# A change to a kernel

A Trainium2 kernel in raw Bass. Each change is traced through the code before it is run; then its result is given, and at the end why.

## The inputs

From the reference program:

~~~python
D_MODEL = 1024
BATCH = 1
SEQ = 256
DEPTH = 2
N_MIXERS = 2
N_META = 16
D_FF = 2816
CONV_WIDTH = 3
HEAD_DIM = 64
V_DIM = 2 * HEAD_DIM
N_HEADS = D_MODEL // (2 * HEAD_DIM)
ROT_DIM = HEAD_DIM // 4
ROPE_THETA = 500000.0
Q_BLOCK = 128
FRONT_PAD = Q_BLOCK - N_META
N_CONV_LAYERS = (DEPTH + N_MIXERS - 1) // N_MIXERS
N_ATTN_LAYERS = DEPTH // N_MIXERS
NORM_EPS = 1e-6
SUBLN_EPS = 1e-5
NEG_INF = -1e30
DEPTH_2 = 1
HEAD_DIM_2 = 128
DSA_HEADS = 4
MOBA_HEADS = 4
IDX_HEADS = 8
IDX_DIM = 64
DSA_TOPK_MAX = 256
MOBA_BLOCK = 256
MOBA_TOPK = 3
D_FF_2 = -(-8 * D_MODEL // 768) * 256
ROPE_THETA_2 = 10000.0
EPS = 1e-6
NEG = -1e30
DSA_Q_BLOCK = 128
MOBA_Q_BLOCK = 32
DSA_W = DSA_HEADS * HEAD_DIM_2
MOBA_W = MOBA_HEADS * HEAD_DIM_2
IN_SIZES = (DSA_W, DSA_W, DSA_W, IDX_HEADS * IDX_DIM, IDX_DIM, IDX_HEADS,
            MOBA_W, MOBA_W, MOBA_W, D_MODEL, D_MODEL)
IN_W = sum(IN_SIZES)
N_MOD = 6
_drawn_inputs = setup_inputs
def setup_inputs(seed=0):
    out = dict(first_inputs(seed))
    for name, value in second_inputs(seed + 1).items():
        if name != "x":
            out[name + "_2"] = value
    return out
def setup_inputs(seed=0):
    import zlib
    import numpy as np
    out = dict(_drawn_inputs(seed))
    spreads = {}
    factors = {'attn_subln_g': 4.648,
     'ln_ffn2': 3.121,
     'b_mod_2': 3.16,
     'g_mix_norm_2': 8.0,
     'g_ffn_norm_2': 6.875,
     'g_q_dsa_2': 8.0,
     'g_k_dsa_2': 8.0,
     'g_q_moba_2': 8.0,
     'g_k_moba_2': 8.0}
    for name, (base, spread) in spreads.items():
        noise = np.random.default_rng([zlib.crc32(name.encode()), seed]).standard_normal(out[name].shape)
        drawn = base * np.exp(spread * noise) if base else spread * noise
        out[name] = __import__('jax').numpy.asarray(drawn.astype(out[name].dtype))
    for name, factor in factors.items():
        out[name] = (out[name] * factor).astype(out[name].dtype)
    return out
~~~

## The kernel

This version passes the check below. Parts that the changes do not touch are left out, as marked.

~~~python
import math
from contextlib import ExitStack
import numpy as np
import concourse.bass as bass
from concourse import mybir
F32, F32R, BF16 = mybir.dt.float32, mybir.dt.float32r, mybir.dt.bfloat16
ACT = mybir.ActivationFunctionType
ALU = mybir.AluOpType
AX = mybir.AxisListType
P = 128
D = 1024
KT = D // P
SEQ, META = 256, 16
# ... lines 14 to 16 left out
UNIT = 2048
RING = 4
GROUP = 4
# ... lines 20 to 22 left out
EPS, SUBLN_EPS = 1e-6, 1e-5
HEADS1, HEADS2, IDX_HEADS = 8, 4, 8
TOPK = min(256, SEQ // 4)
IDX_SCALE = (IDX_HEADS ** -0.5) * (64 ** -0.5)
MOD_UNITS = 24
MOD_PARTS = 4
MOD_PER = MOD_UNITS // MOD_PARTS
COPIED = 5
PITCH = 320
V_LN = 0
# ... lines 33 to 35 left out
V_GFFN = V_GMIX + 8
V_GQK = V_GFFN + 8
# ... lines 38 to 40 left out
V_ALL = V_LAM + 4
C_ONES, C_IDENT, C_ROT1, C_ROT2, C_ROTI, C_COS1, C_SIN1, C_MASK = 0, 128, 256, 384, 512, 640, 912, 1184
# ... lines 43 to 48 stand in the diff
        self.cols = SEQ + 2 if name == "gate_up" and plan["u"] > N_SHIFTED else tokens
        self.u0, self.t0 = plan["u"], plan["t"]
# ... lines 51 to 61 left out
        done = self.t0
# ... lines 63 to 68 stand in the diff
                last = n % 2 == 1
            if last:
                done += 8 if k_outer else GROUP
                plan["used"].append(("tile_done", done))
            else:
                plan["mid"] += 1
# ... lines 75 to 80 stand in the diff
def build(nc, w_units, mod_units, x_in, vectors, constants, tables2, out):
    ctx = ExitStack()
    with ctx:
        def sb(name, shape, dt=F32):
            return ctx.enter_context(nc.sbuf_tensor(name, shape, dt))
        def sem(name):
            return ctx.enter_context(nc.semaphore(name))
        plan = {"u": 0, "t": 0, "quad": False, "mid": 0, "used": [], "tails": 0, "after_tail": True}
        stages = {}
        def stage(name, key, units, tiles, tokens, k_outer, quad=False):
            stages[key] = Stage(plan, name, units, tiles, tokens, k_outer, quad,
                                tail=k_outer and key not in ("br_dsa", "br_moba"))
        for layer in range(2):
# ... lines 94 to 100 left out
            else:
                stage("qkv", "qkv", 12, 24, TOK, False, True)
# ... lines 103 to 109 stand in the diff
        stage("gate_up", ("up", 4), 22, 44, SEQ, False)
# ... lines 111 to 129 left out
        def at(name, offset, shape, dt=F32):
            return nc.alloc_sbuf_tensor_at(name, shape, dt, offset=arena_at + offset)
# ... lines 132 to 144 left out
        KB = 1024
        qkv2 = {n: at(n, i * 4 * KB, [P, 4, SEQ]) for i, n in enumerate(("q_a", "k_a"))}
        v_a = at("v_a", 8 * KB, [P, 2, HEADS2, P])
# ... lines 148 to 158 stand in the diff
        z_hi = at("z_hi", 16 * KB, [P, 8, SEQ], F32R)
        z_lo = at("z_lo", 24 * KB, [P, 8, SEQ], F32R)
        raw = sb("raw_weights", [P, RING, UNIT])
        w_hi = sb("w_hi", [P, RING, UNIT], F32R)
        w_lo = sb("w_lo", [P, RING, UNIT], F32R)
# ... lines 164 to 168 left out
        x_hi = nc.alloc_sbuf_tensor_at("x_hi", [P, KT, PITCH], F32R, offset=x_at)
        x_lo = nc.alloc_sbuf_tensor_at("x_lo", [P, KT, PITCH], F32R, offset=x_at + x_bytes)
# ... lines 171 to 189 left out
        vec = sb("vec", [P, V_ALL])
# ... lines 191 to 197 stand in the diff
        con = sb("con", [P, C_KEPT])
# ... lines 199 to 203 left out
        ones, ident, rot2, rot_i = (con[:, c * P:c * P + P] for c in range(4))
        rot1, cos1, sin1 = tab1[:, 0:P], tab1[:, P:P + TOK], tab1[:, P + TOK:P + 2 * TOK]
        ps = ctx.enter_context(nc.psum_tensor("ps", [P, 8, 512], F32))
        raw_loaded = [sem(f"raw_loaded{i}") for i in range(RING)]
# ... lines 208 to 210 left out
        S = {n: sem(n) for n in (
# ... lines 212 to 215 left out
            "silu_c_ready", "mod_first", "mod_used", "mod_psum", "mod_evicted", "lam_in", "lam_sums", "lam_exp",
# ... lines 217 to 222 stand in the diff
            def __init__(self):
                self.n = {}
            def up(self, name, k=1):
                self.n[name] = self.n.get(name, 0) + k
                return self.n[name]
# ... lines 228 to 234 stand in the diff
            return (st.t0 + 7) % 8
# ... lines 236 to 241 left out
        def _(sp):
            sp.dma_start(vec[:, :], vectors).then_inc(vectors_loaded, 16)
# ... lines 244 to 274 left out
        def _(pe):
# ... lines 276 to 284 left out
            def wait_bank(st, t, shift=0):
                n = st.evicted(t - (3 if st.quad else 7))
                if t < st.t0 + 8:
                    if st.after_tail:
                        return
# ... lines 290 to 297 stand in the diff
                    pe.wait_ge(S["lo_ready"], u + 1 + 4 * i)
                    for kk in range(4):
                        k = 4 * half + kk
                        hi_first = x_base is not None and k == 0 and st.u0 > 0
# ... lines 302 to 308 stand in the diff
                                hi_passes(ps[:, st.bank(t), 0:st.cols], u % RING, m * P, xs[0][:, 0, 0:st.cols])
                        if x_base is not None:
# ... lines 311 to 321 stand in the diff
                                    bank_busy(m)
# ... lines 323 to 329 left out
                    if half == 0:
                        ins.then_inc(S["weights_used"], 1)
# ... lines 332 to 456 left out
            def bank7_free():
                for name, n in (("v_stored", c.now("turned")), ("rotation_read", c.now("rotated")),
                                ("head_std", c.now("head_sums")), ("act_in_ready", I0["qkv"] + c.now("head_spread"))):
                    if n:
                        pe.wait_ge(S[name], n)
# ... lines 462 to 464 left out
                pe.wait_ge(S["tile_evicted"], qkv.evicted(qkv.t0 + GROUP * (V_GROUP[g] + 1)))
# ... lines 466 to 476 left out
                pe.wait_ge(S["tile_evicted"], qkv.evicted(qkv.t0 + GROUP * (QK_GROUP[g] + 1)))
# ... lines 478 to 511 left out
            def head_sums(squares, bank, columns=range(8), last=7):
                for n in columns:
                    ins = pe.matmul(ps[:, bank, n:n + 1], squares[:, n // 2, (n % 2) * P:(n % 2) * P + P], ones[:, 0:1],
                                    start=True, stop=True)
                if columns[-1] == last:
                    ins.then_inc(S["head_sums"], 1)
                    c.up("head_sums")
            def head_spread(heads, banks):
                pe.wait_ge(S["head_columns"], c.now("head_sums"))
                for h, bank in zip(heads, (b for b in banks for _ in range(2))):
                    for half in range(2):
                        n = 2 * h + half
                        ins = pe.matmul(ps[:, bank, (n % 4) * P:(n % 4) * P + P],
                                        head_col[:, 8 + n:9 + n].broadcast_to([P, P]), ident, start=True, stop=True)
                ins.then_inc(S["head_spread"], 1)
                c.up("head_spread")
# ... lines 528 to 576 left out
                pe.wait_ge(S["tile_evicted"], attn_out.evicted(attn_out.t0))
# ... lines 578 to 644 left out
            def small_group():
                u = w_in.u0
                pe.wait_ge(S["lo_ready"], u + 1)
                for k in range(KT):
# ... lines 649 to 656 left out
                    if 1 <= k < 7:
# ... lines 658 to 665 stand in the diff
                pe.wait_ge(S["tile_evicted"], w_in.evicted(w_in.t0 + GROUP))
                pe.matmul(ps[:, 3, 0:SEQ], rot_i, ki[:, :], start=True, stop=True)
# ... lines 668 to 674 stand in the diff
                c.up("rotated")
            def rotate_qi(r):
                pe.wait_ge(S["tile_evicted"], w_in.evicted(w_in.t0 + GROUP * 2))
                rotate(rot_i, qi, r)
            def idx_scores(r):
                qt, heads = ((0, range(8)), (1, range(4)), (1, range(4, 8)))[r]
                n = P * (qt + 1)
                pe.wait_ge(S["roped"], 3)
                if r:
                    pe.wait_ge(S["idx_relu"], r)
                for b, i in enumerate(heads):
                    rows = slice(64 * (i % 2), 64 * (i % 2) + 64)
                    col = b // 2 * n
# ... lines 688 to 716 stand in the diff
                for comp in range(2):
                    head = 2 * pair + comp
                    pe.matmul(ps[:, 4 + comp, 0:n], q[:, head, P * qt:P * qt + P], k[:, head, 0:n],
                              start=True, stop=False)
                    ins = pe.matmul(ps[:, 4 + comp, 0 if which == 0 else n - P:n], ident_b[:, :], bias,
                                    start=False, stop=True)
                ins.then_inc(S["scored"], 1)
                c.up("scored")
            def turn_p2(s):
                n = s % 2 + 1
                pe.wait_ge(S["weights_ready"], c.up("weights_ready"))
                pe.wait_ge(S["pT_ready"], c.now("p_turned"))
                for comp in range(2):
                    for kt in range(n):
                        col = (comp * n + kt) * P
                        ins = pe.transpose(ps[:, 6, col:col + P], pair_b[:, comp, kt * P:(kt + 1) * P], ident)
                ins.then_inc(S["p_turned"], 1)
                c.up("p_turned")
            def values2(s):
                which, pair, n = s // 4, s // 2 % 2, s % 2 + 1
                v = (v_a, v_b)[which]
                bank7_free()
                pe.wait_ge(S["v_stored"], 6 + 2 * which + n)
                pe.wait_ge(S["pT_ready"], 16 + s + 1)
                for comp in range(2):
                    for kt in range(n):
                        ins = pe.matmul(ps[:, 7, comp * P:comp * P + P], v[:, kt, 2 * pair + comp, :],
# ... lines 744 to 779 stand in the diff
                4: [lambda: scores2(6), lambda: turn_p2(5)], 5: [lambda: values2(5)],
# ... lines 781 to 790 left out
        def _(dve):
# ... lines 792 to 819 left out
            def low_half():
                low_piece(2 if quarters[0] % 2 == 0 else 1)
            def bcast(row, T, n=2):
                return row[:, 0:T].unsqueeze(1).broadcast_to([P, n, T])
# ... lines 824 to 832 left out
                dve.tensor_tensor(gate, ps[:, b:b + 2, 0:C], bcast(rstd, C), ALU.mult).then_inc(S["tile_evicted"], 2)
                dve.wait_ge(S["tile_done"], t + 4 + 8 * i)
                dve.tensor_tensor(up, ps[:, b + 2:b + 4, 0:C], bcast(rstd, C), ALU.mult).then_inc(S["tile_evicted"], 2)
                dve.wait_ge(S["tile_evicted"], st.evicted(t + 4) + 8 * i)
# ... lines 837 to 1008 left out
            def ln(layer, which):
                at_col = V_LN + 8 * (6 * layer + which)
# ... lines 1011 to 1016 stand in the diff
            dve.tensor_scalar(g_out[:, 48:49], vec[:, V_SUB:V_SUB + 1], 1.0 - LAMBDA_INIT, None, ALU.mult)
            dve.tensor_tensor(lam[:, 0:2], vec[:, V_LAM:V_LAM + 4:2], vec[:, V_LAM + 1:V_LAM + 4:2], ALU.mult)
            dve.wait_ge(h_loaded, 16)
            update_and_prepare(TOK, 0, None, ln(0, 0), None, False, stages["up", 0], update=False,
                               between={5: lambda: split_to(1)})
# ... lines 1022 to 1037 left out
            for g in range(6):
# ... lines 1039 to 1045 left out
                                          ALU.mult).then_inc(S["tile_evicted"], 2)
                    dve.wait_ge(S["tile_evicted"], conv.evicted(t + 4))
# ... lines 1048 to 1061 left out
                else:
# ... lines 1063 to 1069 left out
                                          ALU.mult).then_inc(S["tile_evicted"], 2)
                        dve.wait_ge(S["tile_evicted"], conv.evicted(t + 2 + 2 * q))
                        dve.tensor_tensor(dst[:, :, :], dst[:, :, :], f[:, k:k + 2, :], ALU.mult)\
                           .then_inc(S["act_in_ready"], 1)
                    for q, src in enumerate((pair_a, pair_b)):
                        k = 4 * (g - 4) + 2 * q
                        dve.wait_ge(S["a_hi_ready"], E0["conv_in"] + 2 * (g - 4) + q + 1)
                        dve.tensor_tensor(a_lo[:, k:k + 2, 0:TOK], src[:, :, :], a_hi[:, k:k + 2, 0:TOK].bitcast(F32),
                                          ALU.subtract).then_inc(S["a_ready"], 2)
# ... lines 1079 to 1087 left out
            qkv = stages["qkv"]
# ... lines 1089 to 1095 stand in the diff
                    if scaled:
                        ins = dve.tensor_tensor(dst[:, m:m + 2, :], ps[:, b:b + 2, 0:T], bcast(rstd, T), ALU.mult)
                    else:
# ... lines 1099 to 1111 stand in the diff
                col = small[:, s % 4, :]
                dve.wait_ge(S["probs_ready"], 2 * s + 2)
# ... lines 1114 to 1117 left out
            def combine(s):
                n = META + P * (s % 2 + 1)
                col = factors()
# ... lines 1121 to 1131 left out
                dve.tensor_tensor(turned, ps[:, bank, 0:TOK], sin1, ALU.mult).then_inc(S["rotation_read"], 1)
                dve.tensor_tensor(x, x, cos1, ALU.mult).then_inc(S["vec_chain"], 1)
# ... lines 1134 to 1136 left out
            def head_roots(first=0, last=7):
                dve.wait_ge(S["head_std"], c.up("head_std"))
                dve.reciprocal(head_col[:, 8 + first:9 + last], head_col[:, first:last + 1]).then_inc(S["head_columns"], 1)
# ... lines 1140 to 1261 left out
                dve.tensor_tensor(x, x, cos, ALU.mult).then_inc(S["vec_chain"], 1)
                dve.wait_ge(S["rotation_read"], c.up("rotation_read"))
                dve.wait_ge(S["vec_chain"], c.up("vec_chain"))
                dve.tensor_tensor(x, x, dst, ALU.add).then_inc(S["roped"], 1)
# ... lines 1266 to 1280 left out
            def take_best(qt, times):
                x = score[:, qt, 0:P * (qt + 1)]
                for _ in range(times):
                    chain(dve.max(top8[:, :], x))
                    chain(dve.match_replace(x, top8[:, :], x, TAKEN))
            def select(qt):
                n = P * (qt + 1)
                x = score[:, qt, 0:n]
# ... lines 1289 to 1302 stand in the diff
                dve.wait_ge(S["p_turned"], c.now("p_turned"))
# ... lines 1304 to 1306 left out
                ins.then_inc(S["weights_ready"], 1)
# ... lines 1308 to 1330 stand in the diff
            dve.wait_ge(S["tile_done"], w_in.t0 + 4)
            dve.tensor_copy(ki[:, :], ps[:, 0, 0:SEQ])
            dve.tensor_copy(wi_T[:, :], ps[:, 1, 0:SEQ]).then_inc(S["tile_evicted"], 4)
            dve.wait_ge(S["tile_evicted"], w_in.evicted(w_in.t0 + 4))
# ... lines 1335 to 1340 stand in the diff
            low_half()
# ... lines 1342 to 1348 stand in the diff
            low_half()
# ... lines 1350 to 1391 stand in the diff
            peak2(4)
# ... lines 1393 to 1418 left out
                                  ALU.mult).then_inc(S["tile_evicted"], 2)
# ... lines 1420 to 1426 left out
                                      ALU.mult).then_inc(S["tile_evicted"], 2)
                if 1 <= n < 5:
                    m = 2 * (n - 1)
                    dve.wait_ge(S["tile_evicted"], moba.evicted(moba.t0 + m + 2))
# ... lines 1431 to 1449 left out
        def _(act):
# ... lines 1451 to 1477 left out
                act.wait_ge(S["tile_evicted"], st.evicted(t + 2) + 8 * i)
# ... lines 1479 to 1579 left out
            def soften(n, scale):
                s = c.now("scored")
                c.up("scored")
                col = small[:, s % 4, :]
                act.wait_ge(S["max_ready"], s + 1)
                if s:
# ... lines 1586 to 1594 stand in the diff
                act.activation(pT1[:, 0:w, :], ps[:, 6, 0:w * P].rearrange("p (w n) -> p w n", w=w), ACT.Copy)\
                   .then_inc(S["pT_ready"], 1)
            def store_o(s):
                head, cols = s // 2, slice(P * (s % 2), P * (s % 2) + P)
                act.wait_ge(S["pv_done"], s + 1)
                act.activation(o1[:, head, cols], ps[:, 6, 3 * P:4 * P], ACT.Copy).then_inc(S["o_evicted"], 1)
                if s == 8:
                    act.wait_ge(S["head_sums"], 1)
                act.activation(f[:, head % 4, cols], ps[:, 6, 3 * P:4 * P], ACT.Square).then_inc(S["head_sq"], 1)
# ... lines 1604 to 1619 left out
            def split():
                split_to(nxt[0] + 1)
# ... lines 1622 to 1694 left out
# ... lines 1695 to 1708 stand in the diff
                    act.wait_ge(S["idx_used"], 1)
# ... lines 1710 to 1720 stand in the diff
                act.activation(pT2[:, 0:w, :], ps[:, 6, 0:w * P].rearrange("p (w n) -> p w n", w=w), ACT.Copy)\
                   .then_inc(S["pT_ready"], 1)
            def store_o2(s):
                head = 4 * (s // 4) + 2 * (s // 2 % 2)
                cols = slice(P * (s % 2), P * (s % 2) + P)
                act.wait_ge(S["pv_done"], 16 + s + 1)
                act.activation(f[:, head:head + 2, cols], ps[:, 7, 0:2 * P].rearrange("p (a n) -> p a n", a=2), ACT.Copy)\
                   .then_inc(S["o_evicted"], 1)
            def branch_hi(which):
                heads = slice(4 * which, 4 * which + 4)
                act.wait_ge(S["o_evicted"], 16 + 4 * which + 4)
# ... lines 1732 to 1751 stand in the diff
# ... lines 1752 to 1755 left out
            store_p2(1)
# ... lines 1757 to 1774 stand in the diff
            exps2(5)
# ... lines 1776 to 1789 left out
# ... lines 1790 to 1796 stand in the diff
            split_to(end_of(dsa) + 3)
            split_to(end_of(moba) + 3)
            for m in range(0, 8, 2):
                act.wait_ge(S["act_in_ready"], I0["br"] + m // 2 + 1)
                act.activation(z_hi[:, m:m + 2, :], gates[:, m:m + 2, :], ACT.Copy).then_inc(S["a_hi_ready"], 1)
            up4 = stages["up", 4]
            act.wait_ge(S["mod_evicted"], MOD_PARTS)
# ... lines 1804 to 1829 left out
        half = dim // 2
        inv = (f32(theta) ** (-np.arange(0, dim, 2, dtype=f32) / f32(dim))).astype(f32)
        ang = (np.arange(tokens, dtype=f32)[None, :] * inv[:, None]).astype(f32)
        cos, sin = np.ones((P, tokens), f32), np.zeros((P, tokens), f32)
# ... lines 1834 to 1902 left out
~~~

## The check

Each version is built for the chip and then run in the instruction-level simulator with its race detector on. The run must end, and the outputs must be finite and agree with the reference within bounds. A version can fail by a data race, a semaphore race, a deadlock, NaN or inf, wrong values, a read of memory that it has not written, or a refusal by the build. The simulator fills memory that was never written with NaN and refuses most reads of bytes that still belong to an earlier tile.

## Change 1, to the kernel above

~~~diff
--- before.py
+++ after.py
@@ -43,6 +43,7 @@
 C_ALL = C_MASK + TOK
 C_KEPT = 4 * P
 N_SHIFTED = 190
+FIRST_ROW, ROW_GROUPS = 3, 6
 class Stage:
     def __init__(self, plan, name, units, tiles, tokens, k_outer, quad_banks=False, tail=False):
         self.name, self.units, self.tiles, self.T = name, units, tiles, tokens
@@ -63,6 +64,13 @@
         for n in range(units):
             if k_outer:
                 last = n == units - 1
+            elif name == "w_in" and FIRST_ROW <= n < FIRST_ROW + 2 * ROW_GROUPS:
+                if (n - FIRST_ROW) % 2 == 1:
+                    plan["used"].append(("rows_done", n - FIRST_ROW + 1))
+                else:
+                    plan["mid"] += 1
+                    plan["used"].append(("weights_used", plan["mid"]))
+                continue
             elif name == "w_in":
                 last = n % 2 == 0
             else:
@@ -75,6 +83,10 @@
                 plan["used"].append(("weights_used", plan["mid"]))
     def evicted(self, t):
         return t - self.e_shift
+    def tile(self, g):
+        if self.name != "w_in":
+            return self.t0 + GROUP * g
+        return self.t0 + GROUP * (g + 1 if g == 0 else g + 1 - ROW_GROUPS)
     def bank(self, t):
         first = 2 * GROUP if self.name == "w_in" else GROUP
         return (t - self.t0) % 4 if self.quad and t >= self.t0 + first else t % 8
@@ -103,7 +115,7 @@
                 stage("proj", "attn_out", 4, 8, SEQ, True)
                 stage("gate_up", ("up", 3), 22, 44, SEQ, False)
                 stage("down", ("down", 3), 11, 8, SEQ, True)
-        stage("w_in", "w_in", 23, 48, SEQ, False, True)
+        stage("w_in", "w_in", 23, 24, SEQ, False, True)
         stage("proj", "br_dsa", 2, 8, SEQ, True)
         stage("proj", "br_moba", 2, 8, SEQ, True)
         stage("proj", "w_out", 4, 8, SEQ, True)
@@ -148,11 +160,14 @@
         qkv2["q_b"] = at("q_b", 16 * KB, [P, 4, SEQ])
         qkv2["k_b"] = at("k_b", 20 * KB, [P, 4, SEQ])
         v_b = at("v_b", 24 * KB, [P, 2, HEADS2, P])
-        v2_T = at("v2_T", 12 * KB, [P, 4, SEQ])
+        row_k = at("row_k", 12 * KB, [P, 2, HEADS2, P])
         qi = at("qi", 28 * KB, [P, 4, SEQ])
         gates = at("gates", 32 * KB, [P, 16, SEQ])
+        row_tab = at("row_tab", 40 * KB, [P, 4, 2, 2, P])
         work1 = at("work1", 48 * KB, [P, 4, SEQ])
         work2 = at("work2", 52 * KB, [P, 4, SEQ])
+        row_parts = at("row_parts", 48 * KB, [P, 2, HEADS2, P])
+        row_out = at("row_out", 52 * KB, [P, 2, HEADS2, P])
         tab = at("tab", 56 * KB, [P, 4, SEQ])
         o2_hi = at("o2_hi", 0, [P, 8, SEQ], F32R)
         o2_lo = at("o2_lo", 8 * KB, [P, 8, SEQ], F32R)
@@ -191,7 +206,9 @@
         g_out = sb("g_out", [P, 49])
         gain2 = sb("gain2", [P, 16])
         silu_c = sb("silu_c", [P, KT])
-        eps = sb("eps", [P, 3])
+        eps = sb("eps", [P, 4])
+        q_col = sb("q_col", [P, 2, 8])
+        row_sum = sb("row_sum", [P, 8])
         small = sb("small", [P, 4, 8])
         lam = sb("lam", [P, 8])
         head_col = sb("head_col", [P, 16])
@@ -217,6 +234,8 @@
             "turned", "v_stored", "rotated", "rotation_read", "normed_heads", "roped", "qk_ready",
             "head_sq", "head_sums", "head_std",
             "scored", "max_ready", "probs_ready", "weights_ready", "p_turned", "pT_ready", "pv_done", "o_evicted",
+            "rows_done", "row_sums", "row_scaled", "row_products", "row_roped", "rows_turned", "rows_stored",
+            "tab_scaled", "tab_turned", "tab_stored",
             "idx_scored", "idx_relu", "idx_used", "sel_ready", "gate_ready",
             "vec_chain")}
         class Count:
@@ -228,7 +247,8 @@
             def now(self, name):
                 return self.n.get(name, 0)
         QK_GROUP, V_GROUP = (0, 2, 3, 5), (1, 4)
-        V_GROUP2 = (1, 4)
+        ROW_BANKS = ((0, 1), (2, 3))
+        ROW_V, ROW_QK = (0, 3), (1, 2, 4, 5)
         def end_of(st):
             return st.u0 + st.units
         def side_bank(st):
@@ -290,8 +310,20 @@
                     if st.first_fresh:
                         n = st.evicted(st.t0)
                 elif st.name == "w_in" and t < st.t0 + 3 * GROUP:
-                    n = st.evicted(st.t0 + GROUP)
+                    m = t - st.t0 - 2 * GROUP
+                    rows_free(ROW_GROUPS - 2 + m // 2, m % 2)
+                    return
                 pe.wait_ge(S["tile_evicted"], n + shift)
+            def rows_free(j, qt):
+                if j in ROW_V:
+                    pe.wait_ge(S["v_stored"], 6 + 2 * ROW_V.index(j) + qt + 1)
+                    return
+                n = ROW_QK.index(j)
+                if n % 2 == 0:
+                    pe.wait_ge(S["row_sums"], 2 * n + qt + 1)
+                    pe.wait_ge(S["row_products"], 2 * n + qt + 1)
+                else:
+                    pe.wait_ge(S["row_scaled"], n - 1 + qt + 1)
             def group(st, g, xs, i=0, x_base=None, bank_busy=None, between=None):
                 for half in range(2):
                     u = st.u0 + 2 * g + half + (1 if st.name == "w_in" else 0)
@@ -302,7 +334,7 @@
                         if hi_first:
                             pe.wait_ge(S["x_hi_ready"], x_base + 1)
                             for m in range(GROUP):
-                                t = st.t0 + GROUP * g + m + (4 if st.name == "w_in" else 0)
+                                t = st.tile(g) + m
                                 wait_bank(st, t, 8 * i)
                                 if bank_busy is not None:
                                     bank_busy(m)
@@ -311,11 +343,11 @@
                             pe.wait_ge(S["x_ready"], x_base + k + 1)
                         if hi_first:
                             for m in range(GROUP):
-                                t = st.t0 + GROUP * g + m + (4 if st.name == "w_in" else 0)
+                                t = st.tile(g) + m
                                 pe.matmul(ps[:, st.bank(t), 0:st.cols], w_hi[:, u % RING, m * P:m * P + P],
                                           xs[1][:, 0, 0:st.cols], start=False, stop=False)
                         for m in range(0 if not hi_first else GROUP, GROUP):
-                            t = st.t0 + GROUP * g + m + (4 if st.name == "w_in" else 0)
+                            t = st.tile(g) + m
                             if k == 0:
                                 wait_bank(st, t, 8 * i)
                                 if bank_busy is not None:
@@ -658,8 +690,8 @@
                         mod_sums(3, 2, range(2 * k - 2, 2 * k))
             def bank7_free():
                 for name, n in (("v_stored", c.now("turned")), ("rotation_read", c.now("rotated")),
-                                ("head_std", c.now("head_sums")), ("normed_heads", c.now("head_spread") - 4),
-                                ("o_evicted", c.now("pv_done"))):
+                                ("head_std", c.now("head_sums")), ("tab_stored", c.now("tab_turned")),
+                                ("rows_stored", c.now("rows_turned")), ("o_evicted", c.now("pv_done"))):
                     if n:
                         pe.wait_ge(S[name], n)
             def key_and_weights():
@@ -668,7 +700,8 @@
                 for qt in range(2):
                     ins = pe.transpose(ps[:, 3, SEQ + qt * P:SEQ + (qt + 1) * P], wi_T[:, qt * P:(qt + 1) * P], ident)
                 ins.then_inc(S["rotated"], 1)
-                c.up("rotated")
+                ki_rotated.append(c.up("rotated"))
+            ki_rotated = []
             def rotate(matrix, src, r):
                 bank7_free()
                 pe.matmul(ps[:, 7, :], matrix, src[:, 2 * r:2 * r + 2, :], start=True, stop=True).then_inc(S["rotated"], 1)
@@ -688,29 +721,55 @@
                     ins = pe.matmul(ps[:, 4 + i % 2, col:col + n],
                                     qi[rows, i // 2, P * qt:P * qt + P], ki[rows, 0:n], start=True, stop=True)
                 ins.then_inc(S["idx_scored"], 1)
-            def turn_v(g, kt):
+            def turn_tab(n):
                 bank7_free()
-                pe.wait_ge(S["tile_evicted"], w_in.evicted(w_in.t0 + GROUP * (V_GROUP2[g] + 2)))
-                for m in range(4):
-                    ins = pe.transpose(ps[:, 7, m * P:(m + 1) * P], v2_T[:, m, kt * P:(kt + 1) * P], ident)
-                ins.then_inc(S["turned"], 1)
-                c.up("turned")
-            def qk_sums():
+                pe.wait_ge(S["tab_scaled"], n + 1)
+                for comp in range(2):
+                    for qt in range(2):
+                        at_col = (2 * comp + qt) * P
+                        ins = pe.transpose(ps[:, 7, at_col:at_col + P], gates[:, 2 * n + comp, qt * P:(qt + 1) * P], ident)
+                ins.then_inc(S["tab_turned"], 1)
+                c.up("tab_turned")
+            def turn_rows(n, qt):
                 bank7_free()
-                pe.wait_ge(S["head_sq"], c.up("head_sq"))
-                head_sums(f[:, 4:8, :], 7)
-            def qk_spread(r):
-                bank7_free()
-                head_spread((2 * r, 2 * r + 1), (7,))
-            def qk_rotate(name, r):
-                pe.wait_ge(S["normed_heads"], c.now("head_spread") - 4 - 1 + r)
-                rotate(rot2, qkv2[name], r)
+                pe.wait_ge(S["row_roped"], 2 * n + qt + 1)
+                for m in range(HEADS2):
+                    ins = pe.transpose(ps[:, 7, m * P:(m + 1) * P], row_out[:, qt, m, :], ident)
+                ins.then_inc(S["rows_turned"], 1)
+                c.up("rows_turned")
+            def rows(j, between):
+                for half in range(2):
+                    u = w_in.u0 + FIRST_ROW + 2 * j + half
+                    pe.wait_ge(S["lo_ready"], u + 1)
+                    for kk in range(4):
+                        k = 4 * half + kk
+                        wh, wl = (w[:, u % RING, 4 * P * kk:4 * P * (kk + 1)] for w in (w_hi, w_lo))
+                        for qt in range(2):
+                            if k == 0 and j == 0:
+                                pe.wait_ge(S["tile_evicted"], w_in.evicted(w_in.t0 + GROUP))
+                            elif k == 0 and j == 1 and qt == 0:
+                                pe.wait_ge(S["mod_evicted"], MOD_PARTS)
+                            elif k == 0 and j == 1:
+                                pe.wait_ge(S["rotation_read"], ki_rotated[0])
+                            elif k == 0:
+                                rows_free(j - 2, qt)
+                            dst = ps[:, ROW_BANKS[j % 2][qt], :]
+                            xh, xl = (x[:, k, qt * P:(qt + 1) * P] for x in (x_hi, x_lo))
+                            pe.matmul(dst, xh, wh, start=k == 0, stop=False)
+                            pe.matmul(dst, xl, wh, start=False, stop=False)
+                            ins = pe.matmul(dst, xh, wl, start=False, stop=k == KT - 1)
+                            if k == KT - 1:
+                                ins.then_inc(S["rows_done"], 1)
+                        for job in between.get(k, ()):
+                            job()
+                        if k == 3:
+                            ins.then_inc(S["weights_used"], 1)
             def scores2(s):
                 which, pair, qt = s // 4, s // 2 % 2, s % 2
                 q, k = (qkv2["q_a"], qkv2["k_a"]) if which == 0 else (qkv2["q_b"], qkv2["k_b"])
                 n = P * (qt + 1)
                 bias = sel[:, qt, 0:n] if which == 0 else mask[:, TOK - P:TOK]
-                pe.wait_ge(S["roped"], 7 if which == 0 else 11)
+                pe.wait_ge(S["rows_stored"], 4 if which == 0 else 8)
                 pe.wait_ge(S["sel_ready"], 2)
                 pe.wait_ge(S["idx_relu"], 3)
                 pe.wait_ge(S["probs_ready"], 2 * c.now("scored"))
@@ -744,36 +803,24 @@
                                         pT2[:, comp * n + kt, :], start=kt == 0, stop=kt == n - 1)
                 ins.then_inc(S["pv_done"], 1)
                 c.up("pv_done")
-            def qk_jobs(name):
-                return {0: [lambda: qk_sums()], 2: [lambda: qk_spread(0)], 3: [lambda: qk_spread(1)],
-                        4: [lambda: qk_rotate(name, 0)], 5: [lambda: qk_rotate(name, 1)]}
             small_group()
             xs = (x_hi, x_lo)
             group(w_in, 0, xs, between={1: [lambda: key_and_weights()]})
-            def first_banks(m):
-                if m == 2:
-                    pe.wait_ge(S["mod_evicted"], 4)
-                if m == 3:
-                    pe.wait_ge(S["rotation_read"], c.now("rotated"))
-            group(w_in, 1, xs, bank_busy=first_banks, between={
-                0: [lambda: rotate_qi(0)], 1: [lambda: rotate_qi(1)],
-                3: [lambda: idx_scores(0)], 6: [lambda: idx_scores(1)]})
-            group(w_in, 2, xs, between={
-                0: [lambda: turn_v(0, 0)], 1: [lambda: turn_v(0, 1)], 2: [lambda: idx_scores(2)]})
-            group(w_in, 3, xs, between=qk_jobs("q_a"))
-            group(w_in, 4, xs, between=qk_jobs("k_a"))
-            group(w_in, 5, xs, between={
-                0: [lambda: turn_v(1, 0)], 1: [lambda: turn_v(1, 1)],
-                2: [lambda: scores2(0)],
-                4: [lambda: scores2(1), lambda: turn_p2(0)], 5: [lambda: values2(0)],
-                6: [lambda: scores2(2), lambda: turn_p2(1)], 7: [lambda: values2(1)]})
-            group(w_in, 6, xs, between={
-                0: [lambda: scores2(3), lambda: turn_p2(2)],
-                1: [lambda: values2(2), lambda: qk_sums()],
-                2: [lambda: turn_p2(3)],
-                3: [lambda: values2(3), lambda: qk_spread(0)], 4: [lambda: qk_spread(1)],
-                5: [lambda: qk_rotate("q_b", 0)], 6: [lambda: qk_rotate("q_b", 1)]})
-            group(w_in, 7, xs, between=qk_jobs("k_b"))
+            rows(0, {
+                0: [lambda: rotate_qi(0)], 1: [lambda: rotate_qi(1)], 2: [lambda: turn_tab(0)],
+                3: [lambda: idx_scores(0)], 4: [lambda: turn_tab(1)], 6: [lambda: idx_scores(1)]})
+            rows(1, {0: [lambda: turn_tab(2)], 1: [lambda: turn_tab(3)], 2: [lambda: idx_scores(2)]})
+            rows(2, {4: [lambda: turn_rows(0, 0)], 6: [lambda: turn_rows(0, 1)]})
+            rows(3, {6: [lambda: turn_rows(1, 0)], 7: [lambda: turn_rows(1, 1)]})
+            rows(4, {
+                1: [lambda: scores2(0)],
+                3: [lambda: scores2(1), lambda: turn_p2(0)], 4: [lambda: values2(0)],
+                5: [lambda: scores2(2), lambda: turn_p2(1)], 6: [lambda: values2(1)],
+                7: [lambda: scores2(3), lambda: turn_p2(2)]})
+            rows(5, {
+                0: [lambda: values2(2)], 1: [lambda: turn_p2(3)], 2: [lambda: values2(3)],
+                4: [lambda: turn_rows(2, 0)], 6: [lambda: turn_rows(2, 1)]})
+            group(w_in, 7, xs, between={5: [lambda: turn_rows(3, 0)], 7: [lambda: turn_rows(3, 1)]})
             group(w_in, 8, xs, between={
                 0: [lambda: scores2(4)],
                 2: [lambda: scores2(5), lambda: turn_p2(4)], 3: [lambda: values2(4)],
@@ -1011,6 +1058,7 @@
                 return vec[:, at_col:at_col + 8]
             dve.memset(eps[:, 0:1], EPS)
             dve.memset(eps[:, 1:2], SUBLN_EPS)
+            dve.memset(eps[:, 3:4], P * EPS)
             dve.wait_ge(vectors_loaded, 16)
             for n in range(4):
                 dve.tensor_scalar(g_out[:, 8 * n:8 * n + 8], ln(n // 2, 1 + 4 * (n % 2)), 0.5, None, ALU.mult)
@@ -1089,7 +1137,7 @@
             tail(stages["down", 2], g_out[:, 16:24], qkv, ln(1, 2))
             before_evictions(qkv, part=2)
             def evict4(st, g, dst, T, scaled):
-                t = st.t0 + GROUP * g + (4 if st.name == "w_in" else 0)
+                t = st.tile(g)
                 for m in (0, 2):
                     b = st.bank(t + m)
                     dve.wait_ge(S["tile_done"], t + m + 2)
@@ -1099,13 +1147,17 @@
                         ins = dve.tensor_copy(dst[:, m:m + 2, :], ps[:, b:b + 2, 0:T])
                     ins.then_inc(S["tile_evicted"], 2)
                 dve.wait_ge(S["tile_evicted"], st.evicted(t + 4))
-            def maxima(n, scale):
+            def maxima(n, scale, by=None):
                 s = c.now("scored")
                 c.up("scored")
                 col = small[:, s % 4, :]
                 dve.wait_ge(S["scored"], s + 1)
                 chain(dve.tensor_reduce(col[:, 0:2], ps[:, 4:6, 0:n], AX.X, ALU.max))
-                dve.tensor_scalar(col[:, 2:4], col[:, 0:2], -scale, None, ALU.mult).then_inc(S["max_ready"], 1)
+                if by is None:
+                    ins = dve.tensor_scalar(col[:, 2:4], col[:, 0:2], -scale, None, ALU.mult)
+                else:
+                    ins = dve.scalar_tensor_tensor(col[:, 2:4], col[:, 0:2], -1.0, by, ALU.mult, ALU.mult)
+                ins.then_inc(S["max_ready"], 1)
             def factors():
                 s = c.now("weights_ready")
                 c.up("weights_ready")
@@ -1289,14 +1341,38 @@
                 chain(dve.tensor_scalar(x, x, TAKEN / 2, NEG, ALU.is_gt, ALU.mult))
                 dve.tensor_tensor(sel[:, qt, 0:n], x, mask[:, META + P - P * qt:META + P - P * qt + n],
                                   ALU.add).then_inc(S["sel_ready"], 1)
-            def qk_norm(n, name, r):
-                x = qkv2[name][:, 2 * r:2 * r + 2, :].rearrange("p a n -> p (a n)")
-                dve.wait_ge(S["head_spread"], c.up("head_spread"))
-                dve.scalar_tensor_tensor(x, x, vec[:, V_GQK + n:V_GQK + n + 1], ps[:, 7, :], ALU.mult, ALU.mult)\
-                   .then_inc(S["normed_heads"], 1)
-                dve.wait_ge(S["normed_heads"], c.up("normed_heads"))
+            def scale_tables():
+                for n in range(4):
+                    dve.tensor_scalar(gates[:, 2 * n:2 * n + 2, :], tab[:, 0:2, :], vec[:, V_GQK + n:V_GQK + n + 1], None,
+                                      ALU.mult).then_inc(S["tab_scaled"], 1)
+            def row_roots(n):
+                dve.wait_ge(S["head_std"], c.up("head_std"))
+                dst = q_col[:, n // 2, :] if n % 2 == 0 else head_col[:, 8:16]
+                dve.reciprocal(dst, head_col[:, 0:8]).then_inc(S["head_columns"], 1)
+            def row_rope(n, qt):
+                if n % 2 == 0:
+                    j = ROW_QK[n]
+                    src = ps[:, ROW_BANKS[j % 2][qt], :].rearrange("p (a n) -> p a n", a=HEADS2)
+                    dve.wait_ge(S["rows_done"], 2 * j + qt + 1)
+                else:
+                    src = row_k[:, qt, :, :]
+                    dve.wait_ge(S["row_scaled"], n - 1 + qt + 1)
+                dve.wait_ge(S["tab_stored"], 4)
+                straight, crossed, dst = row_parts[:, 0, :, :], row_parts[:, 1, :, :], row_out[:, qt, :, :]
+                cos, sin = (bcast(row_tab[:, n, comp, qt, :], P, HEADS2) for comp in range(2))
+                dve.tensor_tensor(straight, src, cos, ALU.mult).then_inc(S["vec_chain"], 1)
+                dve.tensor_tensor(crossed, src, sin, ALU.mult).then_inc(S["row_products"], 1)
+                dve.wait_ge(S["vec_chain"], c.up("vec_chain"))
+                dve.wait_ge(S["row_products"], c.up("row_products"))
+                if n:
+                    dve.wait_ge(S["rows_turned"], 2 * n - 2 + qt + 1)
+                half = P // 2
+                dve.tensor_tensor(dst[:, :, 0:half], straight[:, :, 0:half], crossed[:, :, half:P], ALU.subtract)
+                dve.tensor_tensor(dst[:, :, half:P], straight[:, :, half:P], crossed[:, :, 0:half], ALU.add)\
+                   .then_inc(S["row_roped"], 1)
             def peak2(s):
-                maxima(P * (s % 2 + 1), P ** -0.5)
+                first = 4 * (s % 2) + 2 * (s // 2 % 2)
+                maxima(P * (s % 2 + 1), None, q_col[:, s // 4, first:first + 2])
             def normalise(s):
                 n = P * (s % 2 + 1)
                 col = factors()
@@ -1308,23 +1384,6 @@
                 c.up("p_turned")
             def store(g, dst):
                 evict4(w_in, g, dst[:, :, :], SEQ, False)
-            def qk_jobs(n, name, best=0):
-                low_half()
-                low_half()
-                if best:
-                    take_best(1, 1)
-                head_roots()
-                low_half()
-                if best > 1:
-                    take_best(1, 1)
-                qk_norm(n, name, 0)
-                if best > 2:
-                    take_best(1, 1)
-                qk_norm(n, name, 1)
-                if best > 3:
-                    take_best(1, best - 3)
-                rotation(work1, 0, qkv2[name], 0)
-                rotation(work1, 0, qkv2[name], 1)
             u0 = w_in.u0
             split_to(u0 + 4)
             mod_evict(3, 2)
@@ -1335,6 +1394,7 @@
             split_to(u0 + 5)
             dve.wait_ge(tables_loaded, 16)
             rotation(work1[:, 0, :], 1, ki[:, :])
+            scale_tables()
             split_to(u0 + 6)
             store(0, qi)
             rotation(work1, 1, qi, 0)
@@ -1342,7 +1402,6 @@
             rotation(work1, 1, qi, 1)
             low_half()
             idx_add(0)
-            store(1, v2_T)
             low_half()
             low_half()
             idx_add(1)
@@ -1350,42 +1409,53 @@
             low_half()
             idx_add(2)
             take_best(0, TOPK // 8 - 3)
-            store(2, qkv2["q_a"])
-            low_half()
-            qk_jobs(0, "q_a", 4)
-            store(3, qkv2["k_a"])
-            low_half()
-            qk_jobs(1, "k_a", TOPK // 8 - 4)
-            dve.wait_ge(S["turned"], 8)
-            store(4, v2_T)
+            row_rope(0, 0)
+            low_half()
+            row_rope(0, 1)
+            low_half()
+            row_roots(0)
             take_best(0, 3)
+            low_half()
+            low_half()
+            take_best(1, 1)
+            low_half()
+            take_best(1, 2)
+            row_roots(1)
+            low_half()
+            take_best(1, 2)
+            row_rope(1, 0)
+            low_half()
+            row_rope(1, 1)
+            low_half()
+            take_best(1, 3)
             for qt in range(2):
                 select(qt)
-            low_half()
-            low_half()
-            low_half()
             peak2(0)
+            low_half()
             normalise(0)
             peak2(1)
             low_half()
             normalise(1)
             peak2(2)
             low_half()
-            store(5, qkv2["q_b"])
             normalise(2)
             peak2(3)
             low_half()
             normalise(3)
-            head_roots()
-            low_half()
-            qk_norm(2, "q_b", 0)
-            qk_norm(2, "q_b", 1)
-            rotation(work1, 0, qkv2["q_b"], 0)
-            rotation(work1, 0, qkv2["q_b"], 1)
-            store(6, qkv2["k_b"])
-            low_half()
-            low_half()
-            qk_jobs(3, "k_b")
+            row_rope(2, 0)
+            low_half()
+            row_rope(2, 1)
+            row_roots(2)
+            low_half()
+            low_half()
+            low_half()
+            low_half()
+            row_roots(3)
+            low_half()
+            row_rope(3, 0)
+            low_half()
+            row_rope(3, 1)
+            low_half()
             store(7, gates[:, 0:4, :])
             low_half()
             low_half()
@@ -1586,9 +1656,9 @@
                     act.wait_ge(S["weights_ready"], s)
                 for comp in range(2):
                     act.activation(pair_a[:, comp, 0:n], ps[:, 4 + comp, 0:n], ACT.Exp, bias=col[:, 2 + comp:3 + comp],
-                                   scale=scale, accum_out=col[:, 4 + comp:5 + comp]).then_inc(S["probs_ready"], 1)
+                                   scale=scale[comp], accum_out=col[:, 4 + comp:5 + comp]).then_inc(S["probs_ready"], 1)
             def exps(s):
-                soften(META + P * (s % 2 + 1), 64 ** -0.5)
+                soften(META + P * (s % 2 + 1), (64 ** -0.5, 64 ** -0.5))
             def store_p(s):
                 w = s % 2 + 2
                 act.wait_ge(S["p_turned"], c.up("p_turned"))
@@ -1695,14 +1765,37 @@
             before_evictions(up3, side_bank(up3))
             gate_up(3)
             tail(stages["down", 3], w_in, None, full=True)
-            def qk_squares(group, name):
-                act.wait_ge(S["tile_evicted"], w_in.evicted(w_in.t0 + GROUP * (group + 2)))
-                act.activation(f[:, 4:8, 0:SEQ], qkv2[name][:, :, :], ACT.Square).then_inc(S["head_sq"], 1)
-            def qk_std(n):
-                act.wait_ge(S["head_sums"], 3 + n + 1)
+            def row_squares(n, qt):
+                j = ROW_QK[n]
+                act.wait_ge(S["rows_done"], 2 * j + qt + 1)
+                for m in range(HEADS2):
+                    ins = act.activation(f[:, 4 + m, qt * P:(qt + 1) * P], ps[:, ROW_BANKS[j % 2][qt], m * P:(m + 1) * P], ACT.Square,
+                                         accum_out=row_sum[:, 4 * qt + m:4 * qt + m + 1])
+                ins.then_inc(S["row_sums"], 1)
+            def row_std(n):
+                act.wait_ge(S["row_sums"], 2 * n + 2)
                 act.wait_ge(S["head_columns"], 3 + n)
-                act.activation(head_col[:, 0:8], ps[:, 7, 0:8], ACT.Sqrt,
-                               bias=eps[:, 0:1], scale=1.0 / P).then_inc(S["head_std"], 1)
+                bias, scale = (eps[:, 3:4], 1.0) if n % 2 == 0 else (eps[:, 0:1], 1.0 / P)
+                act.activation(head_col[:, 0:8], row_sum[:, :], ACT.Sqrt, bias=bias, scale=scale)\
+                   .then_inc(S["head_std"], 1)
+            def row_scale(n, qt):
+                j = ROW_QK[n]
+                act.wait_ge(S["head_columns"], 3 + n + 1)
+                if n == 3:
+                    act.wait_ge(S["row_products"], 4)
+                for m in range(HEADS2):
+                    ins = act.activation(row_k[:, qt, m, :], ps[:, ROW_BANKS[j % 2][qt], m * P:(m + 1) * P], ACT.Identity,
+                                         scale=head_col[:, 8 + 4 * qt + m:9 + 4 * qt + m])
+                ins.then_inc(S["row_scaled"], 1)
+            def store_rows(n, qt):
+                dst = qkv2[("q_a", "k_a", "q_b", "k_b")[n]]
+                act.wait_ge(S["rows_turned"], 2 * n + qt + 1)
+                act.activation(dst[:, :, qt * P:(qt + 1) * P], ps[:, 7, :].rearrange("p (a n) -> p a n", a=HEADS2),
+                               ACT.Copy).then_inc(S["rows_stored"], 1)
+            def store_tab(n):
+                act.wait_ge(S["tab_turned"], n + 1)
+                act.activation(row_tab[:, n, :, :, :], ps[:, 7, :].rearrange("p (a b n) -> p a b n", a=2, b=2),
+                               ACT.Copy).then_inc(S["tab_stored"], 1)
             def relu(r):
                 act.wait_ge(S["idx_scored"], r + 1)
                 if r == 2:
@@ -1710,11 +1803,14 @@
                 dst = (work1, work2)[r % 2][:, :, :].rearrange("p (b a) n -> p b (a n)", b=2)
                 act.activation(dst, ps[:, 4:6, :], ACT.Relu).then_inc(S["idx_relu"], 1)
             def store_v2(n):
-                act.wait_ge(S["turned"], 6 + n + 1)
-                act.activation((v_a, v_b)[n // 2][:, n % 2, :, :], ps[:, 7, :].rearrange("p (a n) -> p a n", a=4),
+                j, qt = ROW_V[n // 2], n % 2
+                act.wait_ge(S["rows_done"], 2 * j + qt + 1)
+                act.activation((v_a, v_b)[n // 2][:, qt, :, :],
+                               ps[:, ROW_BANKS[j % 2][qt], :].rearrange("p (a n) -> p a n", a=HEADS2),
                                ACT.Copy).then_inc(S["v_stored"], 1)
             def exps2(s):
-                soften(P * (s % 2 + 1), P ** -0.5)
+                first = 4 * (s % 2) + 2 * (s // 2 % 2)
+                soften(P * (s % 2 + 1), [q_col[:, s // 4, first + comp:first + comp + 1] for comp in range(2)])
             def store_p2(s):
                 w = 2 * (s % 2 + 1)
                 act.wait_ge(S["p_turned"], c.up("p_turned"))
@@ -1732,20 +1828,34 @@
                 act.activation(o2_hi[:, heads, :], f[:, heads, 0:SEQ], ACT.Copy).then_inc(S["a_hi_ready"], 1)
             split_to(w_in.u0 + 6)
             split()
+            store_tab(0)
             relu(0)
+            store_tab(1)
             split()
             relu(1)
-            split()
             store_v2(0)
             store_v2(1)
+            store_tab(2)
+            store_tab(3)
+            split()
             relu(2)
             split()
-            for n, (group, name) in enumerate(((2, "q_a"), (3, "k_a"))):
-                split()
-                qk_squares(group, name)
-                qk_std(n)
-                split()
-            split()
+            row_squares(0, 0)
+            row_squares(0, 1)
+            row_std(0)
+            split()
+            store_rows(0, 0)
+            split()
+            store_rows(0, 1)
+            row_squares(1, 0)
+            row_squares(1, 1)
+            row_std(1)
+            row_scale(1, 0)
+            row_scale(1, 1)
+            split()
+            store_rows(1, 0)
+            split()
+            store_rows(1, 1)
             store_v2(2)
             store_v2(3)
             exps2(0)
@@ -1757,18 +1867,27 @@
             exps2(2)
             store_o2(1)
             split()
-            qk_squares(5, "q_b")
             store_p2(2)
             exps2(3)
             store_o2(2)
-            qk_std(2)
+            row_squares(2, 0)
+            row_squares(2, 1)
+            row_std(2)
             store_p2(3)
             store_o2(3)
             split()
-            split()
-            qk_squares(6, "k_b")
-            qk_std(3)
-            split()
+            store_rows(2, 0)
+            split()
+            store_rows(2, 1)
+            row_squares(3, 0)
+            row_squares(3, 1)
+            row_std(3)
+            row_scale(3, 0)
+            row_scale(3, 1)
+            split()
+            store_rows(3, 0)
+            split()
+            store_rows(3, 1)
             split()
             exps2(4)
             store_p2(4)
@@ -1790,7 +1909,7 @@
             split()
             split()
             for k in range(4):
-                act.wait_ge(S["tile_evicted"], w_in.evicted(w_in.t0 + GROUP * (k + 9)))
+                act.wait_ge(S["tile_evicted"], w_in.evicted(w_in.t0 + GROUP * (k + 3)))
                 act.activation(gates[:, 4 * k:4 * k + 4, :], gates[:, 4 * k:4 * k + 4, :], ACT.Sigmoid)\
                    .then_inc(S["gate_ready"], 1)
             dsa, moba = stages["br_dsa"], stages["br_moba"]
~~~

### Trace

1. Hunks in order.
- `FIRST_ROW, ROW_GROUPS = 3, 6`. Units 3..14 of `w_in` release on `weights_used` (first half) or `rows_done` (second half).
- `tile(g)`; `w_in` shrinks from 48 to 24 tiles.
- Arena: `row_k` replaces `v2_T` at 12 KB; `row_tab` at 40 KB; `row_parts` at 48 KB; `row_out` at 52 KB.
- `eps` grows; `q_col` and `row_sum` are new; ten new semaphores; `ROW_BANKS` uses banks 0..3.
- PE: `wait_bank`, `rows_free`, `bank7_free`, `turn_tab`, `turn_rows`, `rows`, `scores2` waits, new schedule.
- DVE: `maxima(by)`, `scale_tables`, `row_roots`, `row_rope`, new schedule.
- ACT: `soften` with pointer scales, `row_squares`, `row_std`, `row_scale`, `store_rows`, `store_tab`, `store_v2`, new schedule, sigmoid wait `k + 3`.

2. Tile numbers. `tile(0)=t0+4`, `tile(7)=t0+8`, `tile(10)=t0+20`, ending at t0+24. The sigmoid for k=0 waits t0+12, the end of group 7; k=3 waits t0+24. Ring release: n=4 gives `("rows_done", 2)` and n=14 gives 12; each `rows(j)` adds 2. `plan["mid"]` rises once per row group, and `rows` increments `weights_used` once at k==3, on the last matmul. The counts agree.

3. Who reads the row banks? With `ROW_QK = (1, 2, 4, 5)`, n=0 is j=1 (banks 2, 3), n=1 is j=2 (banks 0, 1), n=2 is j=4 (banks 0, 1), n=3 is j=5 (banks 2, 3). For odd n only ACT reads PSUM: `row_squares`, then `row_scale`; DVE takes `src = row_k[:, qt, :, :]` in SBUF. For even n two engines read the bank.
- ACT `row_squares(0, 0)`: `act.wait_ge(S["rows_done"], 2 * j + qt + 1)` = 3, then four Square reads of `ps[:, 2, m*P:(m+1)*P]`.
- DVE `row_rope(0, 0)`: `dve.wait_ge(S["rows_done"], 2 * j + qt + 1)` = 3, `tab_stored` 4, then two `tensor_tensor` reads of `ps[:, 2, :]`.
Both cover all 128 partitions of bank 2.

4. Does any wait order those two readers? DVE before `row_rope(0, 0)`: `idx_add(2)`, `take_best`, `low_half`. `tab_stored` 4 comes from `store_tab(3)`, which ACT runs before `relu(2)` and so before `row_squares(0, 0)`. Nothing from DVE waits on `row_sums`; `head_std` is first awaited in `row_roots(0)`, after both ropes. ACT before `row_squares(0, 0)`: `relu(2)`, `split()`; none of the printed waits names `row_products` or `vec_chain`. The bodies of `low_piece`, `idx_add` and ACT's `split_to` are left out. By position, a DVE wait there on an ACT split can place DVE after the squares only if that split follows them; ACT's next `split()` follows `row_std(0)`.

5. Which split does DVE need before `row_rope(0, 0)`? ACT does `split_to(u0+6)`, then splits reach u0+7, u0+8, u0+9 (before `relu(2)`) and u0+10 (before `row_squares(0, 0)`). DVE does `split_to(u0+6)` and then halves: at least five `low_half` calls are printed before the rope, and some context lines stand outside the hunks. Eight halves would finish unit u0+9, which needs only the split before the squares. With a ring of 4, unit u0+10 needs the slot of u0+6, which is released at `rows_done` 4, and DVE's rope needs only 3. So no printed chain puts the rope after the squares, nor the squares after the rope. The Trainium skill, "PSUM — Partial Sum Buffer", states that two engines on one bank × quadrant collide, ScalarE read against VectorE read included, and that readers get wrong data. Bank 2 has an unordered cross-engine pair; bank 3 repeats it for qt=1, and banks 0, 1 for n=2. `rows_free` waiting on both `row_sums` and `row_products` fits with readers that may run side by side.

6. Bank reuse by PE. `rows(0)` waits for eviction of t0+4; group 0 uses `t % 8` banks whose value depends on the unprinted t0. `rows(1)` waits `mod_evicted` for bank 2 and `rotation_read` for bank 3. Bank 3 also holds the transposed `wi_T`, whose reader is left out. `rows(2)` waits `v_stored` 7, 8; `rows(3)` waits `row_sums`, `row_products` 1, 2; `rows(4)` waits `row_scaled` 1, 2; `rows(5)` waits `v_stored` 9, 10. Group 7, m=0..3, calls `rows_free(4,0),(4,1),(5,0),(5,1)` for banks 0, 1, 2, 3 with `row_sums` 5, 6 and `row_scaled` 3, 4. Each matches its last reader.

7. Deadlock? `rows(3)` k=0 needs DVE `row_rope(0, qt)`, which needs only `rows_done` 3, 4. `turn_rows(0, 0)` in `rows(2)` needs `row_roped` 1 and `head_std` ≥ PE's `head_sums` count, fixed by layer 1. `row_rope(1, qt)` waits `rows_turned` qt+1, done in `rows(2)`. `scores2(0)` waits `rows_stored` 4, produced by ACT after `turn_rows(1, 1)`. `row_scale(3)` waits `row_products` 4, given by `row_rope(1, 1)`, guarding `row_k`. No cycle appears in the printed waits.

8. Aliases. `row_tab` spans 40–48 KB (4·2·2·128·4 = 8192 bytes), that is `gates[8:16]`; `scale_tables` writes `gates[0:8]`, 32–40 KB, which is disjoint. `gates[8:12]` is stored after group 9, long after the last rope in DVE order. `row_parts` lies on `work1` and `row_out` on `work2`; both are written under their own name before they are read, after `idx_add(2)` in DVE order. `row_parts` is rewritten by the next rope with no wait on `row_roped`; both are on DVE, a weaker hazard than step 5.

9. Same-engine accumulator. `row_std` waits `row_sums` 2n+2 before reading `row_sum`. The next `row_squares` overwrites `row_sum` on ACT after `store_rows` waits. `q_col` is read by ACT after `max_ready`, which follows `row_roots` on DVE; closed.

10. Arithmetic. For q, sqrt(sum + P·eps) = sqrt(P)·rms, so its reciprocal carries the 128^-0.5 scale; index `4*qt + 2*pair` matches `row_sum`. The crossed term for output i is src[i+64]·sin[i+64]·g[i+64], which keeps the gain with its source element, given equal sin in both halves. Matmul outputs are 512 fp32, one bank. Each DVE op has one PSUM input. Values look sound.

11. Weighing. The counts, reuse waits and arithmetic close. The finding is step 5: `row_squares(0, 0)` on ACT and `row_rope(0, 0)` on DVE read bank 2 released by the same `rows_done` value with no order between them, which holds on every schedule and is met right after `rows(1)`. Doubt remains over the omitted split bodies and over whether read against read is flagged. The forecast is a PSUM bank conflict reported as a data race.

Verdict before the run: it fails with a data race (chance of passing: 27 in 100).

### Result

The version failed with a data race.

~~~text
PsumBankConflict: PSUM bank conflict (core 0): DVE READ(ps) and the earlier Activation READ(ps) both use PSUM bank 2, partitions 0-31, and nothing orders them: the earlier instruction is Activation instruction #589 and engine DVE is only synchronized with Activation instructions through #584.
Prior Instruction I-13989 : ACT Activation out=[dt.float32@f_set+1904:[[2176, 128], [1, 128]], dt.float32@row_sum_set+3:[[8, 128], [1, 1]]] in=[dt.float32@ps_set+1408:[[4096, 128], [1, 128]], 0, 1, 0] func=ActivationFunctionType.Square  update:S[row_sums]++1
Current Instruction I-12154 : DVE TensorTensor wait:S[tab_stored]>=4 out=[dt.float32@row_parts_73_set:[[1024, 128], [1, 512]]] in=[dt.float32@ps_set+1024:[[4096, 128], [1, 512]], dt.float32@row_tab_70_set:[[2048, 128], [0, 4], [1, 128]]] op=AluOpType.mult  update:S[vec_chain]++1
~~~

## Trying a fix

Step 5 found it: the message's Activation `Square` on PSUM bank 2 is from `row_squares(0, 0)`; the DVE multiply with `S[vec_chain]++1` is the `straight` product of `row_rope(0, 0)`. For n=0 and n=2, `row_rope` needs `row_sums` at `2 * n + qt + 1`.

~~~diff
--- before.py
+++ after.py
@@ -1355,4 +1355,5 @@
                     src = ps[:, ROW_BANKS[j % 2][qt], :].rearrange("p (a n) -> p a n", a=HEADS2)
                     dve.wait_ge(S["rows_done"], 2 * j + qt + 1)
+                    dve.wait_ge(S["row_sums"], 2 * n + qt + 1)
                 else:
                     src = row_k[:, qt, :, :]
~~~

The wait puts both DVE reads after the four squares of each bank: `row_sums` 1 and 2 for n=0, 5 and 6 for n=2. The risk is a deadlock. ACT reaches `row_squares(2, 0)` only after `values2(2)`, which needs unit 13; the printed `low_half` calls reach unit 14 before `row_rope(2, 0)`, so no cycle appears. A hidden race could still show. Chance of passing: 77 in 100.

The patched version failed with a data race.

~~~text
RaceCondition: Single-core race (core 0)
WRITE(row_parts_73) without proper synchronization with prior op READ(row_parts_73) which is DVE instruction #1136, but this WRITE is only synchronized with DVE instructions through #1135.
Prior Instruction I-12159 : DVE TensorTensor wait:S[row_products]>=1 out=[dt.float32@row_out_74_set:[[1024, 128], [128, 4], [1, 64]]] in=[dt.float32@row_parts_73_set:[[1024, 128], [128, 4], [1, 64]], dt.float32@row_parts_73_set+576:[[1024, 128], [128, 4], [1, 64]]] op=AluOpType.subtract 
Current Instruction I-12166 : DVE TensorTensor wait:S[tab_stored]>=4 out=[dt.float32@row_parts_73_set:[[1024, 128], [1, 512]]] in=[dt.float32@ps_set+1536:[[4096, 128], [1, 512]], dt.float32@row_tab_70_set+128:[[2048, 128], [0, 4], [1, 128]]] op=AluOpType.mult  update:S[vec_chain]++1
~~~

### A second try, on top of the first

The first cure held: the bank 2 message is gone, and a race it hid shows. Prior is the subtract of `row_rope(0, 0)`, reading `row_parts`; current is the `straight` product of `row_rope(0, 1)`, from bank 3, rewriting it. Both are DVE, but no wait covers that subtract: `row_products` at 1 covers only the products. Step 8 called this weaker; change 1 brought it with the shared `row_parts`. Waiting for `row_roped` after the last add covers both readers. A like reuse stands on ACT: `row_std(n)` reads `row_sum`, and `row_squares(n + 1, 0)` rewrites it; there the printed waits already cover the read, since `turn_rows(0, 1)` waits for `rows_stored` 1, which follows `row_std(0)`, before it gives the `rows_turned` 2 that `store_rows(0, 1)` waits for. Waiting for `head_columns` at `3 + n` before the squares covers it too, since `row_roots` waits for `head_std`.

~~~diff
--- before.py
+++ after.py
@@ -1372,4 +1372,5 @@
                 dve.tensor_tensor(dst[:, :, half:P], straight[:, :, half:P], crossed[:, :, 0:half], ALU.add)\
                    .then_inc(S["row_roped"], 1)
+                dve.wait_ge(S["row_roped"], 2 * n + qt + 1)
             def peak2(s):
                 first = 4 * (s % 2) + 2 * (s // 2 % 2)
@@ -1770,4 +1771,5 @@
                 j = ROW_QK[n]
                 act.wait_ge(S["rows_done"], 2 * j + qt + 1)
+                act.wait_ge(S["head_columns"], 3 + n)
                 for m in range(HEADS2):
                     ins = act.activation(f[:, 4 + m, qt * P:(qt + 1) * P], ps[:, ROW_BANKS[j % 2][qt], m * P:(m + 1) * P], ACT.Square,
~~~

Each rope gives `row_roped` once, so `2 * n + qt + 1` is met by its own add, and the next write of `row_parts` follows both readers. The `head_columns` wait only comes earlier than the one in `row_std(n)`; `row_roots(n - 1)` needs nothing of `row_squares(n, 0)`, so no cycle appears. The remaining risk is another hidden race in left-out lines, or wrong values. Chance of passing: 76 in 100.

The patched version passed the check.

The run confirms that the build, race detector and outputs hold (the patched version was not run on a chip). The `row_sums` and `row_roped` waits cure the two reported faults. With the `row_sums` wait, the squares and the rope of one bank no longer overlap for n=0 and n=2; the rope of one bank may still run beside the squares of the other. The `head_columns` hunk was not needed: the waits on `rows_stored` 1 and `rows_turned` 2 already put the rewrite of `row_sum` after `row_std(0)`. The first try's "reach unit 14" rests on the left-out bodies of `low_piece` and VectorE's `split_to`.

## Why change 1 failed

The Trainium skill, "PSUM — Partial Sum Buffer", gives the deciding rule: two engines must not access one bank × quadrant together, read against read included. Before the change `evict4` on VectorE read the query and key tiles from PSUM, and ScalarE's `qk_squares` read the SBUF copy after `tile_evicted`, so each of these tiles had one reader in PSUM.

The second rule is the race detector's: an engine that overwrites bytes its own earlier compute instruction read needs a wait or an explicit drain that covers that read. `row_parts` is new with the change.

A chip would be harmed if the PSUM reads overlap: that page records the collision error and wrong data for the readers (not run on a chip here).

The trace in hindsight. Steps 3 to 5 decided the first fault. Step 7's "needs only `rows_done` 3, 4" leaves out the `tab_stored` 4 wait of `row_rope`, which step 4 had listed; `turn_tab(3)` runs in `rows(1)`, so its conclusion stands. Steps 4 and 5 rested on the left-out bodies of `low_piece`, `idx_add` and `split_to`; the first message settles that they give no order for this pair. It also settles step 11's doubt: read against read is flagged.

Step 8 saw the second hazard and set it aside as weaker; the first try's run shows that it fails the check by itself once bank 2 is ordered. Step 9 was right on the like reuse of `row_sum`: `store_rows(0, 1)` waits for `rows_turned` 2, which PE gives only after it has waited for `rows_stored` 1, and `store_rows(0, 0)` raises that after `row_std(0)`. The patched version adds a wait there all the same. Step 11's claim that the reuse waits close is false for `row_parts`. Step 6's "Each matches its last reader" is not borne out by printed lines for bank 3, where the reader of the transposed `wi_T` is left out.

To carry over. When a change lets two of TensorE, VectorE and ScalarE access one PSUM bank in the same quadrant, reads included, check that a chain of waits puts one after the other's completion. A shared wait on the matmul's semaphore orders both after TensorE, not against each other. Check too that a scratch buffer used again on one engine is rewritten only after a wait or an explicit drain that covers its last read.
